# A change to a kernel

A Trainium2 kernel in Tile. Each change is traced through the code before it is run; then its result is given, and at the end why.

## The inputs

From the reference program:

~~~python
D_MODEL = 1024
BATCH = 1
SEQ = 2048
DEPTH = 1
GRID_W = 64
N_HEADS = 8
N_KV_HEADS = 2
HEAD_DIM = 64
GQA_GROUP = N_HEADS // N_KV_HEADS
ATTN_WIDTH = N_HEADS * HEAD_DIM
KV_WIDTH = N_KV_HEADS * HEAD_DIM
LRU_WIDTH = D_MODEL - ATTN_WIDTH
LRU_BLOCKS = 8
LRU_BLOCK = LRU_WIDTH // LRU_BLOCKS
LRU_C = 8.0
LRU_CONV_W = 4
D_FF = 3 * D_MODEL
FFN_CONV_W = 3
Q_BLOCK = 128
ROPE_THETA = 10000.0
EPS = 1e-6
IN_WIDTH = ATTN_WIDTH + 2 * KV_WIDTH + 2 * LRU_WIDTH
kernel_name = "hymba_attn_rglru_convffn_encoder"
_drawn_inputs = setup_inputs
def setup_inputs(seed: int = 0) -> dict:
    key = jax.random.key(seed)
    ks = jax.random.split(key, 32)
    f32 = jnp.float32
    def nrm(k, shape, scale):
        return jax.random.normal(k, shape, f32) * scale
    def gain(k, shape):
        return 1.0 + 0.02 * jax.random.normal(k, shape, f32)
    def lam_init(k):
        u = jax.random.uniform(k, (DEPTH, LRU_WIDTH), f32, 0.9, 0.999)
        a = u ** (1.0 / LRU_C)
        return jnp.log(a) - jnp.log1p(-a)
    L = DEPTH
    return {
        "x": jax.random.normal(ks[0], (BATCH, SEQ, D_MODEL), f32),
        "norm1_g": gain(ks[1], (L, D_MODEL)),
        "w_in": nrm(ks[2], (L, D_MODEL, IN_WIDTH), D_MODEL ** -0.5),
        "q_norm_g": gain(ks[3], (L, HEAD_DIM)),
        "k_norm_g": gain(ks[4], (L, HEAD_DIM)),
        "lru_conv_w": nrm(ks[5], (L, LRU_CONV_W, LRU_WIDTH), LRU_CONV_W ** -0.5),
        "lru_conv_b": nrm(ks[6], (L, LRU_WIDTH), 0.01),
        "wa_f": nrm(ks[7], (L, LRU_BLOCKS, LRU_BLOCK, LRU_BLOCK), LRU_BLOCK ** -0.5),
        "ba_f": nrm(ks[8], (L, LRU_BLOCKS, LRU_BLOCK), 0.01),
        "wx_f": nrm(ks[9], (L, LRU_BLOCKS, LRU_BLOCK, LRU_BLOCK), LRU_BLOCK ** -0.5),
        "bx_f": nrm(ks[10], (L, LRU_BLOCKS, LRU_BLOCK), 0.01),
        "lam_f": lam_init(ks[11]),
        "wa_b": nrm(ks[12], (L, LRU_BLOCKS, LRU_BLOCK, LRU_BLOCK), LRU_BLOCK ** -0.5),
        "ba_b": nrm(ks[13], (L, LRU_BLOCKS, LRU_BLOCK), 0.01),
        "wx_b": nrm(ks[14], (L, LRU_BLOCKS, LRU_BLOCK, LRU_BLOCK), LRU_BLOCK ** -0.5),
        "bx_b": nrm(ks[15], (L, LRU_BLOCKS, LRU_BLOCK), 0.01),
        "lam_b": lam_init(ks[16]),
        "w_out": nrm(ks[17], (L, D_MODEL, D_MODEL), D_MODEL ** -0.5),
        "norm2_g": gain(ks[18], (L, D_MODEL)),
        "w_up": nrm(ks[19], (L, D_MODEL, 2 * D_FF), D_MODEL ** -0.5),
        "up_conv_w": nrm(ks[20], (L, FFN_CONV_W, 2 * D_FF), FFN_CONV_W ** -0.5),
        "up_conv_b": nrm(ks[21], (L, 2 * D_FF), 0.01),
        "w_down": nrm(ks[22], (L, D_FF, D_MODEL), D_FF ** -0.5),
        "final_g": gain(ks[23], (D_MODEL,)),
    }
def setup_inputs(seed=0):
    import zlib
    import numpy as np
    out = dict(_drawn_inputs(seed))
    spreads = {}
    factors = {'norm1_g': 4.126,
     'q_norm_g': 8.0,
     'k_norm_g': 8.0,
     'ba_f': 43.027,
     'bx_f': 40.27,
     'ba_b': 47.772,
     'bx_b': 43.629,
     'norm2_g': 11.763,
     'up_conv_b': 22.38,
     'final_g': 8.447}
    for name, (base, spread) in spreads.items():
        noise = np.random.default_rng([zlib.crc32(name.encode()), seed]).standard_normal(out[name].shape)
        drawn = base * np.exp(spread * noise) if base else spread * noise
        out[name] = __import__('jax').numpy.asarray(drawn.astype(out[name].dtype))
    for name, factor in factors.items():
        out[name] = (out[name] * factor).astype(out[name].dtype)
    return out
~~~

## The kernel

This version passes the check below. Parts that the changes do not touch are left out, as marked.

~~~python
import math
from contextlib import ExitStack
import numpy as np
import concourse.bass as bass
import concourse.tile as tile
from concourse import mybir
from concourse._compat import with_exitstack
F32 = mybir.dt.float32
F32R = mybir.dt.float32r
BF16 = mybir.dt.bfloat16
I32 = mybir.dt.int32
AF = mybir.ActivationFunctionType
ALU = mybir.AluOpType
AX = mybir.AxisListType
PSUM = bass.MemoryType.PSUM
DRAM = bass.MemoryType.DRAM
S = 2048
D = 1024
KT = 8
NB = 4
# ... lines 21 to 23 left out
CT = 4
FT = 24
# ... lines 26 to 32 left out
def advance(g, n):
    for _ in range(n):
        next(g, None)
def tail_part(g, n):
    for _ in range(n):
        next(g, None)
        yield
def chain(*gens):
    for g in gens:
        yield from g
def run_all(*streams):
    live = [[g, 0, n] for g, n in streams if g is not None]
    while live:
        live.sort(key=lambda s: (s[1] + 1) / s[2])
        s = live[0]
        try:
            next(s[0])
            s[1] += 1
        except StopIteration:
            live.remove(s)
@with_exitstack
def block_kernel(ctx, tc, x, g1, wqkv, wxy, qkg, rope, cw, cb, wg, bg, lam, w_out, g2,
                 w_up, ucw, ucb, w_down, gf, ident, out):
    nc = tc.nc
    ACT, DVE, POOL, PE, SP = nc.scalar, nc.vector, nc.gpsimd, nc.tensor, nc.sync
    def dma(out, in_):
        SP.dma_start(out=raw_bits(out), in_=raw_bits(in_))
    const = ctx.enter_context(tc.tile_pool(name="const", bufs=1))
    dram = ctx.enter_context(tc.tile_pool(name="dram", bufs=1, space=DRAM))
    def load_const(name, shape, src):
        t = const.tile(shape, F32, name=name)
        dma(out=t, in_=src)
        return t
    qhi_d = [dram.tile([H * HD, 512], F32R, name=f"qhi_d{c}") for c in range(NB)]
    qlo_d = [dram.tile([H * HD, 512], F32R, name=f"qlo_d{c}") for c in range(NB)]
    khi_d = [dram.tile([128, 512], F32R, name=f"khi_d{c}") for c in range(NB)]
    klo_d = [dram.tile([128, 512], F32R, name=f"klo_d{c}") for c in range(NB)]
    v_d = [dram.tile([128, 4, KV, 128], F32R, name=f"v_d{c}") for c in range(NB)]
    lru_d = [dram.tile([128, 4, S], F32, name=f"lru_d{ct}") for ct in range(CT)]
    o_d = [dram.tile([4, 128, 512], F32, name=f"o_d{c}") for c in range(NB)]
    sig_d = dram.tile([NB * 4, 2, 512], F32, name="sig_d")
    rin_d = dram.tile([NB * 4, 2, 512], F32, name="rin_d")
    x1_d = [dram.tile([4, 128, D], F32, name=f"x1_d{c}") for c in range(NB)]
    h2_d = [dram.tile([128, 2, D], F32R, name=f"h2_d{k}") for k in range(KT)]
    def rsqrt(pool, ss, n, scale, tag):
        v = pool.tile([128, n], F32, tag=f"{tag}v", name=f"{tag}v")
        y = pool.tile([128, n], F32, tag=f"{tag}y", name=f"{tag}y")
        t = pool.tile([128, n], F32, tag=f"{tag}t", name=f"{tag}t")
# ... lines 81 to 87 stand in the diff
        return y
    def split(hi, lo, src, e_hi, e_lo):
        if e_hi is ACT:
            ACT.activation(out=hi, in_=src, func=AF.Copy)
        elif e_hi is POOL:
            POOL.tensor_scalar(hi, src, 1.0, 1.0, ALU.mult, ALU.mult)
# ... lines 94 to 106 stand in the diff
            yield
    with tc.manual_schedule():
        idn = load_const("idn", [128, 128], ident)
        g1_s = load_const("g1_s", [128, KT], g1)
        g2_s = load_const("g2_s", [128, KT], g2)
        rstd1 = const.tile([128, 16], F32, name="rstd1")
        edge = const.tile([128, 2 * KT], F32R, name="edge")
        def opener(stack, side="left"):
            def pool(name, bufs, **kw):
                return stack.enter_context(tc.tile_pool(name=name, bufs=bufs, side=side, **kw))
            return pool
        ph1 = ExitStack()
        pool = opener(ph1)
        hp = pool("hp", 9)
        xp = pool("xp", 4)
        ps_t = pool("ps_t", 2, space=PSUM)
        ps_g = pool("ps_g", 2, space=PSUM)
        phr = ExitStack()
        pool = opener(phr, "right")
        lw = pool("l_w", 1)
# ... lines 127 to 132 stand in the diff
            for r in range(4):
# ... lines 134 to 140 stand in the diff
                    for r in (r0, r0 + 1):
                        junk = t2p.tile([128, D], BF16, tag="gy", name="junk")
                        ACT.activation(out=junk, in_=xt[b][r], func=AF.Square, accum_out=ss[:, r - r0:r - r0 + 1])
                        yield
# ... lines 145 to 160 stand in the diff
        bg_s = lw.tile([128, 4, CT], F32, name="bg_s")
        cw_s = lw.tile([128, CT, 4], F32, name="cw_s")
        cb_s = lw.tile([128, CT], F32, name="cb_s")
        lam_s = lw.tile([128, 2 * CT], F32, name="lam_s")
        w8 = lw.tile([128, 2 * CT], F32, name="w8")
        w8n = lw.tile([128, 2 * CT], F32, name="w8n")
        st = lw.tile([128, CT], F32, name="st")
        def decay():
            a1 = t1.tile([128, 2 * CT], F32, name="la")
            y = t1.tile([128, 2 * CT], F32, name="ly")
            z = t1.tile([128, 2 * CT], F32, name="lz")
            q = t1.tile([128, 2 * CT], F32, name="lq")
            DVE.tensor_scalar(a1, lam_s, -1.0, None, ALU.mult)
            DVE.tensor_tensor(out=a1, in0=a1, in1=lam_s, op=ALU.min)
            ACT.activation(out=y, in_=a1, func=AF.Exp)
            DVE.tensor_scalar(z, y, 2.0, None, ALU.add)
            DVE.reciprocal(out=z, in_=z)
            DVE.tensor_tensor(out=z, in0=z, in1=y, op=ALU.mult)
            DVE.tensor_tensor(out=q, in0=z, in1=z, op=ALU.mult)
            DVE.tensor_scalar(y, q, 1.0 / 17, 1.0 / 15, ALU.mult, ALU.add)
            for c in (13, 11, 9, 7, 5, 3, 1):
                DVE.tensor_tensor(out=y, in0=y, in1=q, op=ALU.mult)
                DVE.tensor_scalar(y, y, 1.0 / c, None, ALU.add)
            DVE.tensor_tensor(out=y, in0=y, in1=z, op=ALU.mult)
            DVE.tensor_scalar(a1, lam_s, -1.0, 0.0, ALU.mult, ALU.max)
            DVE.scalar_tensor_tensor(out=y, in0=y, scalar=2.0, in1=a1, op0=ALU.mult, op1=ALU.add)
            DVE.tensor_scalar(w8, y, 8.0, None, ALU.mult)
            DVE.tensor_scalar(w8n, y, -8.0, None, ALU.mult)
        xr = {}
        def lru(s, e, b):
            n = e - s
            o = s - 512 * b + 4
            for c0 in range(0, CT, 2):
                rt, it, xcs = {}, {}, {}
                for ct in (c0, c0 + 1):
                    xc = t1.tile([128, 512], F32, tag=f"xc{ct % 2}", name="xc")
                    xcs[ct] = xc
                    src = lambda j: xr[b, ct][:, o + j - 2:o + j - 2 + n]
                    POOL.tensor_scalar(xc[:, 0:n], src(0), cw_s[:, ct, 0:1], cb_s[:, ct:ct + 1], ALU.mult, ALU.add)
                    for j in range(1, 4):
                        DVE.scalar_tensor_tensor(out=xc[:, 0:n], in0=src(j), scalar=cw_s[:, ct, j:j + 1],
                                                 in1=xc[:, 0:n], op0=ALU.mult, op1=ALU.add)
                    yield
                for _ in range(6):
                    yield
                for ct in (c0, c0 + 1):
                    for g in range(4):
                        ps = ps_g.tile([128, 512], F32, tag="pg", name="pg")
                        PE.matmul(ps[:, 0:n], lhsT=wg_s[:, g, ct, :], rhs=xcs[ct][:, 0:n], start=True, stop=True)
                        d = t1.tile([128, 512], F32, tag=f"g{g}{ct % 2}", name="gate")
                        ACT.activation(out=d[:, 0:n], in_=ps[:, 0:n], func=AF.Sigmoid, bias=bg_s[:, g, ct:ct + 1])
                        (rt if g % 2 == 0 else it)[ct, g // 2] = d
                        if g % 2:
# ... lines 214 to 327 stand in the diff
            phz = ExitStack()
            ps_q = pool("a_pq", 2, space=PSUM)
            ps_k = pool("a_pk", 2, space=PSUM)
# ... lines 331 to 343 stand in the diff
                tab = s1.tile([128, 2, 2, 4, HD], F32, tag="tab", name="tab")
                for i in range(2):
                    gcos = qkg_s[:, i:i + 1, :].to_broadcast([128, 4, HD])
                    POOL.tensor_tensor(out=tab[:, i, 0], in0=cs[:, 0], in1=gcos, op=ALU.mult)
                    for o in range(2):
                        gs = qkg_s[:, i:i + 1, 32 * (1 - o):32 * (1 - o) + 32].to_broadcast([128, 4, 32])
                        POOL.tensor_tensor(out=tab[:, i, 1, :, 32 * o:32 * o + 32],
                                           in0=cs[:, 1, :, 32 * o:32 * o + 32], in1=gs, op=ALU.mult)
                return tab
            def rope_rows(z, y, tab, i, nh):
                DVE.tensor_tensor(out=z, in0=z, in1=y.to_broadcast([128, nh, HD]), op=ALU.mult)
                t2 = sp_.tile([128, nh, HD], F32, tag="sq", name="t2")
# ... lines 356 to 358 left out
                POOL.tensor_tensor(out=t2.rearrange("p h (o d) -> p h o d", o=2), in0=zs,
                                   in1=sin.to_broadcast([128, nh, 2, 32]), op=ALU.mult)
                DVE.tensor_tensor(out=z, in0=z, in1=cos.to_broadcast([128, nh, HD]), op=ALU.mult)
                DVE.tensor_tensor(out=z, in0=z, in1=t2, op=ALU.add)
            zq_t, zk_t = {}, {}
            def kv_proj(b):
                zk_t[b] = s1.tile([128, 4, 128], F32, tag="zk", name="zk_s")
                ssk = sp_.tile([128, 8], F32, tag="ssk", name="ssk")
                vhl = s1.tile([128, 4, KV, 128], F32R, tag="vhl", name="vhl")
                for r in range(4):
                    rows = slice(r * 128, (r + 1) * 128)
                    ps = ps_k.tile([128, 256], F32, tag="zk", name="zk")
# ... lines 371 to 378 stand in the diff
                    DVE.tensor_reduce(out=ssk[:, r * 2:r * 2 + 2],
                                      in_=sq[:, 0:128].rearrange("p (h d) -> p h d", d=HD), axis=AX.X, op=ALU.add)
                    ACT.activation(out=zk_t[b][:, r, :], in_=ps[:, 0:128], func=AF.Copy)
                    vps = ps[:, 128:256].rearrange("p (g d) -> p g d", d=HD)
                    ACT.activation(out=vhl[:, r, :, 64:128], in_=vps, func=AF.Copy)
                    DVE.tensor_tensor(out=vhl[:, r, :, 0:64], in0=vps, in1=f32(vhl[:, r, :, 64:128]), op=ALU.subtract)
                    yield
                dma(out=v_d[b], in_=vhl)
                zk_t[b, "y"] = rsqrt(sp_, ssk, 8, 1.0 / HD, "r8")
            def to_dram(zs, hi_d, lo_d):
                tp = ps_t.tile([128, 512], F32, tag="tp", name="tz")
                for r in range(4):
                    PE.transpose(tp[:, r * 128:(r + 1) * 128], zs[r], idn)
                th = sp_.tile([128, 512], F32R, tag="th", name="th")
                tl = sp_.tile([128, 512], F32R, tag="tl", name="tl")
                split(th, tl, tp, ACT, DVE)
                dma(out=hi_d, in_=th)
                dma(out=lo_d, in_=tl)
            def k_post(b, tab):
                y = zk_t[b, "y"].rearrange("p (r h o) -> p r h o", r=4, o=1)
                for r in range(4):
                    z = zk_t[b][:, r, :].rearrange("p (h d) -> p h d", d=HD)
                    rope_rows(z, y[:, r], (tab[:, 1, 0, r, :], tab[:, 1, 1, r, :]), 1, 2)
                    yield
                to_dram([zk_t[b][:, r, :] for r in range(4)], khi_d[b], klo_d[b])
                yield
            def q_proj(b):
                ssq = sp_.tile([128, 32], F32, tag="ssq", name="ssq")
                zq_t[b] = []
                for r in range(4):
                    rows = slice(r * 128, (r + 1) * 128)
                    ps = ps_q.tile([128, 512], F32, tag="zq", name="zq")
# ... lines 411 to 418 stand in the diff
                    sq = sp_.tile([128, 512], F32, tag="sq", name="sq")
# ... lines 420 to 426 stand in the diff
                zq_t[b, "y"] = rsqrt(sp_, ssq, 32, 1.0 / HD, "r32")
            def q_post(b, tab):
                y = zq_t[b, "y"].rearrange("p (r h o) -> p r h o", r=4, o=1)
                for r in range(4):
                    z = zq_t[b][r].rearrange("p (h d) -> p h d", d=HD)
                    rope_rows(z, y[:, r], (tab[:, 0, 0, r, :], tab[:, 0, 1, r, :]), 0, 8)
                    yield
                for p in range(4):
                    to_dram([zq_t[b][r][:, p * 128:(p + 1) * 128] for r in range(4)],
                            qhi_d[b][p * 128:(p + 1) * 128, :], qlo_d[b][p * 128:(p + 1) * 128, :])
                    yield
            tabs = {}
            def load_kv(b):
                cols = slice(b * 512, (b + 1) * 512)
                for g in range(KV):
                    dma(out=ka[g][0:64, cols], in_=khi_d[b][g * 64:(g + 1) * 64, :])
# ... lines 443 to 452 stand in the diff
            zps.append(opener(phz, "right")("a_z2", 4))
            ka = [kvp.tile([128, S], F32R, name=f"ka{g}") for g in range(KV)]
            kb = [kvp.tile([65, S], F32R, name=f"kb{g}") for g in range(KV)]
            vt = kvp.tile([128, 16, KV, 130], F32R, name="vt")
# ... lines 457 to 477 stand in the diff
        wop = pool("d_w", 1)
        lp = pool("d_l", 2)
        mlp = pool("d_ml", 2)
        mp = pool("d_m", 2)
        wo_hi = wop.tile([128, KT, D], F32R, name="wo_hi")
        wo_lo = wop.tile([128, KT, D], F32R, name="wo_lo")
        stb = wop.tile([128, CT], F32, name="stb")
        def split_wo():
            for k in range(KT):
                raw = lp.tile([128, D], F32, tag="l", name="raw")
                dma(out=raw, in_=w_out[:, k, :])
                for j in range(4):
                    cols = slice(j * 256, j * 256 + 256)
                    split(wo_hi[:, k, cols], wo_lo[:, k, cols], raw[:, cols], POOL, POOL)
                    yield
        mix = {}
        def mix_lru(v):
            cols = slice(v * 256, (v + 1) * 256)
            def load(ct):
                t = lp.tile([128, 4, 256], F32, tag="l", name="l")
                dma(out=t, in_=lru_d[ct][:, :, cols])
# ... lines 499 to 501 left out
            for ct in range(CT):
                a, bq, hf, gy = (ld[ct][:, i, :] for i in range(4))
                hb = lp.tile([128, 256], F32, tag="hb", name="hb")
                DVE.tensor_tensor_scan(out=hb[:, ::-1], data0=a[:, ::-1], data1=bq[:, ::-1],
                                       initial=0.0 if v == 2 * NB - 1 else stb[:, ct:ct + 1],
# ... lines 507 to 511 left out
                lo = mlp.tile([128, 256], F32R, tag=f"ml{ct}", name="ml")
# ... lines 513 to 517 left out
        def mix_att(v):
# ... lines 519 to 522 left out
            for p in range(4):
                o = o4[:, p, :]
                hi = mp.tile([128, 256], F32R, tag=f"mh{p}", name="mh")
                lo = mp.tile([128, 256], F32R, tag=f"ml{p}", name="ml")
# ... lines 527 to 529 left out
        with ExitStack() as ph:
# ... lines 531 to 537 left out
            ps_mx = pool("c_pmx", 1, space=PSUM)
            ps_s = pool("c_ps", 3, space=PSUM)
# ... lines 540 to 557 left out
            for i in range(2):
                POOL.memset(zz[i], 0.0)
            POOL.memset(ones, 0.0)
            POOL.memset(ones[:, 64:65], 1.0)
            POOL.memset(f32(ones_r), 0.0)
            POOL.memset(f32(ones_r[:, 64:65]), 1.0)
# ... lines 564 to 567 left out
            def max_step(s):
                u, i = divmod(s, 16)
                if u >= NU:
                    return
                qt, kc = divmod(i, 4)
# ... lines 573 to 579 stand in the diff
                if i == 15:
                    DVE.tensor_reduce(out=zz[u % 2][:, :, 64:65], in_=mxt.pop(u), axis=AX.X, op=ALU.max, negate=True)
            def max_row(u):
                if u >= NU:
                    return
                pb[u] = ps = ps_b.tile([65, 512], F32, tag="b", name="b")
                for qt in range(4):
                    PE.transpose(ps[0:65, qt * 128:(qt + 1) * 128], zz[u % 2][:, qt, :], idn)
                ACT.activation(out=qb[u][64:65, :], in_=ps[64:65, :], func=AF.Copy)
            sps, probs, acc, pa, pb, pair = {}, {}, {}, {}, {}, {}
            def score(s):
# ... lines 591 to 595 left out
                ps = ps_s.tile([128, 512], F32, tag="s", name="s")
                PE.matmul(ps, lhsT=ka[g][:, keys], rhs=qa[u], start=True, stop=False)
                PE.matmul(ps, lhsT=kb[g][:, keys], rhs=qb[u], start=False, stop=True)
                sps[s] = ps
            def prob(s):
                if s >= 16 * NU:
                    return
                ps = sps.pop(s)
# ... lines 604 to 626 left out
            def finish(u):
# ... lines 628 to 635 left out
                rows = slice(half * 64, half * 64 + 64)
# ... lines 637 to 702 left out
        with ExitStack() as ph:
# ... lines 704 to 707 left out
            ps_t = pool("d_pt", 2, space=PSUM)
            ps_m = pool("d_pm", 3, space=PSUM)
            h2 = {1: [h2p.tile([128, 2, HALO], F32R, tag=f"h{k}", name="h2") for k in range(KT)]}
            NV = 2 * NB
            xt, x1t = {}, {}
            def load_x(n):
                if n >= 0:
                    xt[n] = xp.tile([128, D], F32, tag="x", name="x_t")
                    dma(out=xt[n], in_=x[n * 128:(n + 1) * 128, :])
            def emit_out(v):
                ss = sp_.tile([128, 2], F32, tag="ss", name="ss")
                x1t[v] = []
                for r in range(2):
                    n0 = 2 * v + 1 - r
                    rows = slice((1 - r) * 128, (2 - r) * 128)
                    ps = [ps_m.tile([128, 512], F32, tag="po", name="po") for _ in range(2)]
                    x1 = xt.pop(n0)
                    for i in range(2):
                        n = 0
                        for k in (4, 5, 6, 7, 0, 1, 2, 3):
                            hi, lo = mix[v, k]
# ... lines 729 to 744 left out
            def emit_h2(v):
                src = x1t.pop(v)
                for k0 in range(0, KT, 2):
                    tp = ps_t.tile([128, 2, 256], F32, tag="tp", name="tp")
# ... lines 749 to 752 left out
                    if v < 4:
                        st_ = hs.tile([128, 2, 2, 256], F32R, tag="st", name="st")
                    for j in range(2):
                        k = k0 + j
                        if v >= 4:
                            hi, lo = (h2[1][k][:, e, 1 + (v - 4) * 256:257 + (v - 4) * 256] for e in range(2))
                        else:
                            hi, lo = st_[:, j, 0, :], st_[:, j, 1, :]
                        ACT.activation(out=hi, in_=tp[:, j], func=AF.Copy, scale=g2_s[:, k:k + 1])
                        DVE.scalar_tensor_tensor(out=lo, in0=tp[:, j], scalar=g2_s[:, k:k + 1], in1=f32(hi),
                                                 op0=ALU.mult, op1=ALU.subtract)
                        for e, t in enumerate((hi, lo)):
                            if v == 4:
                                POOL.tensor_scalar(edge[:, 2 * k + e:2 * k + e + 1], f32(t[:, 0:1]), 1.0, 1.0, ALU.mult, ALU.mult)
                            if v == 3:
                                POOL.tensor_scalar(h2[1][k][:, e, 0:1], f32(t[:, 255:256]), 1.0, 1.0, ALU.mult, ALU.mult)
# ... lines 769 to 771 left out
            for k in range(KT):
                POOL.memset(f32(h2[1][k][:, :, HALO - 1:HALO]), 0.0)
            for n in (15, 14, 13):
                load_x(n)
            for v in range(NV - 1, -1, -1):
                out_ = emit_out(v)
# ... lines 778 to 789 stand in the diff
                if v == NV - 1:
                    load_x(2 * v - 1)
            run_all((emit_h2(0), 4))
        phw.close()
        with ExitStack() as ph:
            pool = opener(ph)
            rawp = pool("e_raw", 3)
# ... lines 797 to 804 left out
            ps_u = pool("e_pu", 1, space=PSUM)
            ps_d = pool("e_pd", 2, space=PSUM)
# ... lines 807 to 811 left out
            def load_w(i):
                if i >= len(steps):
                    return
                f = steps[i][1]
                wts[i] = []
                for t in (f, FT + f):
                    raw = rawp.tile([128, KT, 128], F32, tag="raw", name="raw")
                    dma(out=raw, in_=w_up[t])
                    hi = wup.tile([128, KT, 128], F32R, tag=f"uh{t // FT}", name="uh")
                    lo = wup.tile([128, KT, 128], F32R, tag=f"ul{t // FT}", name="ul")
                    split(hi, lo, raw, POOL if i else ACT, POOL if i else DVE)
                    wts[i].append((hi, lo))
            def load_wd(i):
# ... lines 825 to 827 left out
                raw = rawp.tile([128, D], F32, tag="raw", name="raw")
                dma(out=raw, in_=w_down[f])
                hi = wdp.tile([128, D], F32R, tag="dh", name="dh")
                lo = wdp.tile([128, D], F32R, tag="dl", name="dl")
# ... lines 832 to 847 left out
            def down(i, r):
# ... lines 849 to 851 left out
                rows = slice(r * 128, (r + 1) * 128)
                d = daccs[h][r]
                for j in range(2):
                    cols = slice(j * 512, (j + 1) * 512)
                    ps = ps_d.tile([128, 512], F32, tag="d", name="d")
# ... lines 857 to 868 left out
            def up(i, t):
                h, f = steps[i]
                whi, wlo = wts[i][t]
                ps = ps_u.tile([128, 3, 512], F32, tag=f"u{t}", name="pu")
# ... lines 873 to 964 left out
def kernel(**inputs):
# ... lines 966 to 970 left out
    AW, KW, LW = 512, 128, 512
# ... lines 972 to 974 left out
    wqkv = ktile(np.concatenate([heads(w[:, :AW]), heads(w[:, AW:AW + KW]), w[:, AW + KW:AW + 2 * KW]], 1))
    wxy = w[:, AW + 2 * KW:].reshape(KT, 128, 2 * CT, 128).transpose(2, 1, 0, 3)
    wg = np.zeros((128, 4, CT, 128), np.float32)
    bg = np.zeros((128, 4, CT), np.float32)
    for g, (m, bias) in enumerate((("wa_f", "ba_f"), ("wx_f", "bx_f"), ("wa_b", "ba_b"), ("wx_b", "bx_b"))):
        for ct in range(CT):
# ... lines 981 to 1007 left out
    for name, v in arrays.items():
        v = np.ascontiguousarray(v)
        feed[f"in_{name}"] = v
        args.append(nc.dram_tensor(f"in_{name}", v.shape, mybir.dt.from_np(v.dtype), kind="ExternalInput").ap())
    args.append(nc.dram_tensor("out_0", (S, D), F32, kind="ExternalOutput").ap())
# ... lines 1013 to 1016 left out
~~~

## The check

Each version is built for the chip and then run in the instruction-level simulator with its race detector on. The run must end, and the outputs must be finite and agree with the reference within bounds. A version can fail by a data race, a semaphore race, a deadlock, NaN or inf, wrong values, a read of memory that it has not written, or a refusal by the build. The simulator fills memory that was never written with NaN and refuses most reads of bytes that still belong to an earlier tile. Tile gives a tile its slot at its first write; tiles of one tag take their slots in the order in which the code first writes them, while other ready work may be reordered; a deadlock over slots is found when the kernel is built.

## Change 1, to the kernel above

~~~diff
--- before.py
+++ after.py
@@ -81,7 +81,7 @@
         DVE.tensor_scalar(v, ss, scale, EPS, ALU.mult, ALU.add)
         DVE.tensor_scalar(t.bitcast(I32), v.bitcast(I32), 1, None, ALU.arith_shift_right)
         DVE.tensor_scalar(y.bitcast(I32), t.bitcast(I32), -1, 0x5F3759DF, ALU.mult, ALU.add)
-        for _ in range(4):
+        for _ in range(3):
             DVE.tensor_tensor(out=t, in0=y, in1=y, op=ALU.mult)
             DVE.scalar_tensor_tensor(out=t, in0=t, scalar=-0.5, in1=v, op0=ALU.mult, op1=ALU.mult)
             DVE.scalar_tensor_tensor(out=y, in0=t, scalar=1.5, in1=y, op0=ALU.add, op1=ALU.mult)
@@ -94,13 +94,16 @@
         else:
             DVE.tensor_copy(hi, src)
         e_lo.tensor_tensor(out=lo, in0=src, in1=f32(hi), op=ALU.subtract)
-    def transposed_split(ps_pool, src, g, dst):
+    def transposed_split(ps_pool, src, g, dst, e_hi):
         for k in range(KT):
             tp = ps_pool.tile([128, 512], F32, tag="tp", name="tp")
             for r in range(4):
                 PE.transpose(tp[:, r * 128:(r + 1) * 128], src[r][:, k * 128:(k + 1) * 128], idn)
             hi, lo, done = dst(k)
-            ACT.activation(out=hi, in_=tp, func=AF.Copy, scale=g[:, k:k + 1])
+            if e_hi is ACT:
+                ACT.activation(out=hi, in_=tp, func=AF.Copy, scale=g[:, k:k + 1])
+            else:
+                DVE.tensor_scalar(hi, tp, g[:, k:k + 1], None, ALU.mult)
             DVE.scalar_tensor_tensor(out=lo, in0=tp, scalar=g[:, k:k + 1], in1=f32(hi), op0=ALU.mult, op1=ALU.subtract)
             if done:
                 done()
@@ -127,6 +130,9 @@
         xrp = pool("l_xr", 6)
         t1 = pool("l_t1", 1)
         t2p = pool("l_t2", 2)
+        rawp = pool("b_raw", 2)
+        phy = ExitStack()
+        wyp = opener(phy, "right")("b_wy", 1)
         xt, hT = {}, {}
         def load_x(b):
             xt[b] = []
@@ -134,7 +140,7 @@
                 t = xp.tile([128, D], F32, tag="x", name="x_t")
                 dma(out=t, in_=x[(b * 4 + r) * 128:(b * 4 + r + 1) * 128, :])
                 xt[b].append(t)
-        def prep(b, first):
+        def prep(b, first, eng):
             for r0 in (0, 2):
                 if first:
                     ss = t2p.tile([128, 2], F32, tag="ss", name="ss")
@@ -145,16 +151,16 @@
                     y = rsqrt(t2p, ss, 2, 1.0 / D, "r2")
                     DVE.tensor_copy(rstd1[:, b * 4 + r0:b * 4 + r0 + 2], y)
                 for r in (r0, r0 + 1):
-                    POOL.tensor_scalar(xt[b][r], xt[b][r], rstd1[:, b * 4 + r:b * 4 + r + 1], 1.0, ALU.mult, ALU.mult)
-                    yield
-        def trans(b, after):
+                    eng.tensor_scalar(xt[b][r], xt[b][r], rstd1[:, b * 4 + r:b * 4 + r + 1], 1.0, ALU.mult, ALU.mult)
+                    yield
+        def trans(b, after, e_hi):
             hT[b] = []
             def dst(k):
                 hi = hp.tile([128, 512], F32R, tag="hi", name="h_hi")
                 lo = hp.tile([128, 512], F32R, tag="lo", name="h_lo")
                 hT[b].append((hi, lo))
                 return hi, lo, None
-            yield from transposed_split(ps_t, xt.pop(b), g1_s, dst)
+            yield from transposed_split(ps_t, xt.pop(b), g1_s, dst, e_hi)
             if after is not None:
                 load_x(after)
         wg_s = lw.tile([128, 4, CT, 128], F32, name="wg_s")
@@ -214,114 +220,135 @@
                             POOL.tensor_tensor(out=d[:, 0:n], in0=d[:, 0:n], in1=xcs[ct][:, 0:n], op=ALU.mult)
                         yield
                 us = {}
-                for ct in (c0, c0 + 1):
-                    for dr in range(2):
-                        r = rt[ct, dr]
-                        u = t1.tile([128, 512], F32, tag=f"u{dr}{ct % 2}", name="u")
-                        sq = t2p.tile([128, 512], F32, tag="sq", name="sq")
-                        w = dr * CT + ct
-                        ACT.activation(out=u[:, 0:n], in_=r[:, 0:n], func=AF.Tanh, scale=w8[:, w:w + 1])
-                        ACT.activation(out=r[:, 0:n], in_=r[:, 0:n], func=AF.Exp, scale=w8n[:, w:w + 1])
-                        DVE.tensor_tensor(out=sq[:, 0:n], in0=r[:, 0:n], in1=r[:, 0:n], op=ALU.mult)
-                        DVE.scalar_tensor_tensor(out=u[:, 0:n], in0=sq[:, 0:n], scalar=1.0, in1=u[:, 0:n],
-                                                 op0=ALU.add, op1=ALU.mult)
-                        us[ct, dr] = u
-                        yield
-                for ct in (c0, c0 + 1):
-                    for dr in range(2):
-                        u = us[ct, dr]
-                        ACT.activation(out=u[:, 0:n], in_=u[:, 0:n], func=AF.Sqrt)
-                        if dr == 0 and s == 0:
-                            DVE.memset(u[:, 0:1], 1.0)
-                        if dr == 1 and e == S:
-                            DVE.memset(u[:, n - 1:n], 1.0)
-                        i = it[ct, dr]
-                        DVE.tensor_tensor(out=i[:, 0:n], in0=i[:, 0:n], in1=u[:, 0:n], op=ALU.mult)
-                        if dr == 0:
-                            hf = t2p.tile([128, 512], F32, tag="hf", name="hf")
-                            DVE.tensor_tensor_scan(out=hf[:, 0:n], data0=rt[ct, 0][:, 0:n], data1=i[:, 0:n],
-                                                   initial=0.0 if s == 0 else st[:, ct:ct + 1],
-                                                   op0=ALU.mult, op1=ALU.add)
-                            if e < S:
-                                DVE.tensor_copy(st[:, ct:ct + 1], hf[:, n - 1:n])
-                            dma(out=lru_d[ct][:, 2, s:e], in_=hf[:, 0:n])
-                        else:
-                            dma(out=lru_d[ct][:, 0, s:e], in_=rt[ct, 1][:, 0:n])
-                            dma(out=lru_d[ct][:, 1, s:e], in_=i[:, 0:n])
-                        yield
+                both = [(ct, dr) for ct in (c0, c0 + 1) for dr in range(2)]
+                for ct, dr in both:
+                    r, w = rt[ct, dr], dr * CT + ct
+                    u = us[ct, dr] = t1.tile([128, 512], F32, tag=f"u{dr}{ct % 2}", name="u")
+                    ACT.activation(out=u[:, 0:n], in_=r[:, 0:n], func=AF.Tanh, scale=w8[:, w:w + 1])
+                    ACT.activation(out=r[:, 0:n], in_=r[:, 0:n], func=AF.Exp, scale=w8n[:, w:w + 1])
+                    yield
+                yield
+                yield
+                for ct, dr in both:
+                    r, u = rt[ct, dr], us[ct, dr]
+                    sq = t2p.tile([128, 512], F32, tag="sq", name="sq")
+                    DVE.tensor_tensor(out=sq[:, 0:n], in0=r[:, 0:n], in1=r[:, 0:n], op=ALU.mult)
+                    DVE.scalar_tensor_tensor(out=u[:, 0:n], in0=sq[:, 0:n], scalar=1.0, in1=u[:, 0:n],
+                                             op0=ALU.add, op1=ALU.mult)
+                    yield
+                yield
+                for ct, dr in both:
+                    u = us[ct, dr]
+                    ACT.activation(out=u[:, 0:n], in_=u[:, 0:n], func=AF.Sqrt)
+                yield
+                yield
+                yield
+                for ct, dr in both:
+                    u, i = us[ct, dr], it[ct, dr]
+                    if dr == 0 and s == 0:
+                        DVE.memset(u[:, 0:1], 1.0)
+                    if dr == 1 and e == S:
+                        DVE.memset(u[:, n - 1:n], 1.0)
+                    DVE.tensor_tensor(out=i[:, 0:n], in0=i[:, 0:n], in1=u[:, 0:n], op=ALU.mult)
+                    if dr == 0:
+                        hf = t2p.tile([128, 512], F32, tag="hf", name="hf")
+                        DVE.tensor_tensor_scan(out=hf[:, 0:n], data0=rt[ct, 0][:, 0:n], data1=i[:, 0:n],
+                                               initial=0.0 if s == 0 else st[:, ct:ct + 1],
+                                               op0=ALU.mult, op1=ALU.add)
+                        if e < S:
+                            DVE.tensor_copy(st[:, ct:ct + 1], hf[:, n - 1:n])
+                        dma(out=lru_d[ct][:, 2, s:e], in_=hf[:, 0:n])
+                    else:
+                        dma(out=lru_d[ct][:, 0, s:e], in_=rt[ct, 1][:, 0:n])
+                        dma(out=lru_d[ct][:, 1, s:e], in_=i[:, 0:n])
+                    yield
         pieces = {0: [(0, 510)], 1: [(510, 1022)], 2: [(1022, 1534)], 3: [(1534, 1790), (1790, 2048)]}
         def lru_of(b):
             for s, e in pieces[b]:
                 yield from lru(s, e, b)
-        with ExitStack() as ph:
-            pool = opener(ph)
-            wp = pool("b_w", 1)
-            rawp = pool("b_raw", 2)
-            ps_m = pool("b_pm", 4, space=PSUM)
-            wx = {}
-            def load_w(ct):
-                raw = rawp.tile([128, KT, 128], F32, tag="raw", name="raw")
-                dma(out=raw, in_=wxy[ct])
-                hi = wp.tile([128, KT, 128], F32R, name=f"wx_hi{ct}")
-                lo = wp.tile([128, KT, 128], F32R, name=f"wx_lo{ct}")
-                split(hi, lo, raw, POOL if ct > 3 else ACT, POOL if ct > 3 else DVE)
-                wx[ct] = hi, lo
-            def project(b, ct):
-                w_hi, w_lo = wx[ct]
-                ps = ps_m.tile([128, 512], F32, tag="pm", name="pm")
-                n = 0
-                for k in range(KT):
-                    hi, lo = hT[b][k]
-                    for lh, rh in ((w_hi, hi), (w_hi, lo), (w_lo, hi)):
-                        PE.matmul(ps, lhsT=lh[:, k, :], rhs=rh, start=n == 0, stop=n == 23)
-                        n += 1
-                    if k % 2:
-                        yield
-                if ct < CT:
-                    t = xrp.tile([128, 517], F32, tag="xr", name="xr")
-                    xr[b, ct] = t
-                    if b == 0:
-                        POOL.memset(t[:, 0:4], 0.0)
-                    else:
-                        POOL.tensor_scalar(t[:, 0:4], xr[b - 1, ct][:, 512:516], 1.0, 1.0, ALU.mult, ALU.mult)
-                    if b == NB - 1:
-                        POOL.memset(t[:, 516:517], 0.0)
-                    ACT.activation(out=t[:, 4:516], in_=ps, func=AF.Copy)
+        phm = ExitStack()
+        ps_m = opener(phm)("b_pm", 4, space=PSUM)
+        phx = ExitStack()
+        wxp = opener(phx)("b_wx", 1)
+        wx = {}
+        def load_w(ct, e_hi=POOL, e_lo=POOL):
+            raw = rawp.tile([128, KT, 128], F32, tag="raw", name="raw")
+            dma(out=raw, in_=wxy[ct])
+            wp = wxp if ct < CT else wyp
+            hi = wp.tile([128, KT, 128], F32R, name=f"wx_hi{ct}")
+            lo = wp.tile([128, KT, 128], F32R, name=f"wx_lo{ct}")
+            split(hi, lo, raw, e_hi, e_lo)
+            wx[ct] = hi, lo
+        def project(b, ct):
+            w_hi, w_lo = wx[ct]
+            ps = ps_m.tile([128, 512], F32, tag="pm", name="pm")
+            n = 0
+            for k in range(KT):
+                hi, lo = hT[b][k]
+                for lh, rh in ((w_hi, hi), (w_hi, lo), (w_lo, hi)):
+                    PE.matmul(ps, lhsT=lh[:, k, :], rhs=rh, start=n == 0, stop=n == 23)
+                    n += 1
+                if k % 2 and k < 7:
+                    yield
+            return ps
+        def emit_xr(b):
+            for ct in range(CT):
+                ps = yield from project(b, ct)
+                t = xrp.tile([128, 517], F32, tag="xr", name="xr")
+                xr[b, ct] = t
+                if b == 0:
+                    POOL.memset(t[:, 0:4], 0.0)
                 else:
-                    gy = t2p.tile([128, 512], F32, tag="gy", name="gy")
-                    ACT.activation(out=gy, in_=ps, func=AF.Gelu_apprx_tanh)
-                    dma(out=lru_d[ct - CT][:, 3, b * 512:(b + 1) * 512], in_=gy)
-                yield
-            def emit_xr(b):
-                for ct in range(CT):
-                    yield from project(b, ct)
-            def emit_yr(b):
-                for ct in range(CT):
-                    yield from project(b, CT + ct)
-            load_x(0)
-            load_w(0)
-            load_w(1)
-            for t, src in ((cw_s, cw), (cb_s, cb), (lam_s, lam), (bg_s, bg)):
-                dma(out=t, in_=src)
-            run_all((chain(prep(0, True), trans(0, None)), 16))
-            for ct in range(2, CT):
-                load_w(ct)
-            dma(out=wg_s, in_=wg)
-            load_x(1)
-            for ct in range(CT, 2 * CT):
-                load_w(ct)
-            decay()
-            run_all((emit_xr(0), 20))
-            for b in range(NB - 1):
-                run_all((chain(emit_yr(b), trans(b + 1, (2, 3, 2)[b]), emit_xr(b + 1)), 48), (prep(b + 1, True), 20),
-                        (lru_of(b), 48))
-            tail = lru_of(NB - 1)
-            run_all((emit_yr(NB - 1), 20), (tail_part(tail, 40), 40), (prep(2, False), 8))
+                    POOL.tensor_scalar(t[:, 0:4], xr[b - 1, ct][:, 512:516], 1.0, 1.0, ALU.mult, ALU.mult)
+                if b == NB - 1:
+                    POOL.memset(t[:, 516:517], 0.0)
+                ACT.activation(out=t[:, 4:516], in_=ps, func=AF.Copy)
+                yield
+        def emit_yr(b):
+            got = []
+            for ct in range(CT):
+                ps = yield from project(b, CT + ct)
+                got.append(ps)
+                yield
+            for ct in range(CT):
+                gy = t2p.tile([128, 512], F32, tag="gy", name="gy")
+                ACT.activation(out=gy, in_=got[ct], func=AF.Gelu_apprx_tanh)
+                dma(out=lru_d[ct][:, 3, b * 512:(b + 1) * 512], in_=gy)
+        load_x(0)
+        load_w(0, ACT, DVE)
+        load_w(1, POOL, POOL)
+        for t, src in ((cw_s, cw), (cb_s, cb), (lam_s, lam), (bg_s, bg)):
+            dma(out=t, in_=src)
+        run_all((chain(prep(0, True, DVE), trans(0, None, DVE)), 16))
+        load_w(2, ACT, DVE)
+        load_w(3, ACT, DVE)
+        dma(out=wg_s, in_=wg)
+        load_x(1)
+        for ct in range(CT, 2 * CT):
+            load_w(ct)
+        decay()
+        run_all((emit_xr(0), 16))
+        for b in range(NB - 1):
+            run_all((chain(emit_yr(b), trans(b + 1, (2, 3, 2)[b], DVE), emit_xr(b + 1)), 40),
+                    (prep(b + 1, True, POOL), 20), (lru_of(b), 74))
+        phx.close()
+        wqp = opener(phx)("a_wq", 1)
+        wq_hi = wqp.tile([128, KT, 512], F32R, name="wq_hi")
+        wq_lo = wqp.tile([128, KT, 512], F32R, name="wq_lo")
+        def load_wq():
+            for k in range(0, KT, 2):
+                raw = rawp.tile([128, 2, 512], F32, tag="raw", name="raw")
+                dma(out=raw, in_=wqkv[:, k:k + 2, 0:512])
+                split(wq_hi[:, k:k + 2, :], wq_lo[:, k:k + 2, :], raw, POOL, POOL)
+                yield
+        tail = lru_of(NB - 1)
+        run_all((emit_yr(NB - 1), 16), (tail_part(tail, 62), 62), (prep(2, False, POOL), 8), (load_wq(), 4))
+        phy.close()
+        phm.close()
         phk = ExitStack()
         with ExitStack() as ph:
             pool = opener(ph)
             wp = pool("a_w", 1)
-            rawp = pool("a_raw", 1)
             s1 = pool("a_s1", 1)
             sp_ = pool("a_s", 2)
             zps = [pool("a_z", 4)]
@@ -331,13 +358,12 @@
             qkg_s = wp.tile([128, 2, HD], F32, name="qkg_s")
             dma(out=qkg_s, in_=qkg)
             DVE.tensor_scalar(qkg_s[:, 0, :], qkg_s[:, 0, :], HD ** -0.5, None, ALU.mult)
-            w_hi = wp.tile([128, KT, 768], F32R, name="w_hi")
-            w_lo = wp.tile([128, KT, 768], F32R, name="w_lo")
-            for c0, c1 in ((512, 768), (0, 256), (256, 512)):
-                for k0 in range(0, KT, 4):
-                    raw = rawp.tile([128, 4, 256], F32, tag="raw", name="raw")
-                    dma(out=raw, in_=wqkv[:, k0:k0 + 4, c0:c1])
-                    split(w_hi[:, k0:k0 + 4, c0:c1], w_lo[:, k0:k0 + 4, c0:c1], raw, DVE if c0 == 512 else ACT, DVE)
+            wk_hi = wp.tile([128, KT, 256], F32R, name="wk_hi")
+            wk_lo = wp.tile([128, KT, 256], F32R, name="wk_lo")
+            for k0 in range(0, KT, 4):
+                raw = rawp.tile([128, 4, 256], F32, tag="raw", name="raw")
+                dma(out=raw, in_=wqkv[:, k0:k0 + 4, 512:768])
+                split(wk_hi[:, k0:k0 + 4, :], wk_lo[:, k0:k0 + 4, :], raw, POOL, POOL)
             def tables(b):
                 cs = s1.tile([128, 2, 4, HD], F32, tag="cs", name="cs")
                 dma(out=cs, in_=rope[:, :, b * 4:b * 4 + 4, :])
@@ -371,8 +397,8 @@
                     n = 0
                     for k in range(KT):
                         hi, lo = hT[b][k]
-                        for lh, rh in ((hi, w_hi), (hi, w_lo), (lo, w_hi)):
-                            PE.matmul(ps, lhsT=lh[:, rows], rhs=rh[:, k, 512:768], start=n == 0, stop=n == 23)
+                        for lh, rh in ((hi, wk_hi), (hi, wk_lo), (lo, wk_hi)):
+                            PE.matmul(ps, lhsT=lh[:, rows], rhs=rh[:, k, :], start=n == 0, stop=n == 23)
                             n += 1
                     sq = sp_.tile([128, 512], F32, tag="sq", name="sq")
                     ACT.activation(out=sq[:, 0:128], in_=ps[:, 0:128], func=AF.Square)
@@ -411,8 +437,8 @@
                     n = 0
                     for k in range(KT):
                         hi, lo = hT[b][k]
-                        for lh, rh in ((hi, w_hi), (hi, w_lo), (lo, w_hi)):
-                            PE.matmul(ps, lhsT=lh[:, rows], rhs=rh[:, k, 0:512], start=n == 0, stop=n == 23)
+                        for lh, rh in ((hi, wq_hi), (hi, wq_lo), (lo, wq_hi)):
+                            PE.matmul(ps, lhsT=lh[:, rows], rhs=rh[:, k, :], start=n == 0, stop=n == 23)
                             n += 1
                         if k % 2 and k < 7:
                             yield
@@ -420,7 +446,7 @@
                     ACT.activation(out=sq, in_=ps, func=AF.Square)
                     DVE.tensor_reduce(out=ssq[:, r * 8:r * 8 + 8], in_=sq.rearrange("p (h d) -> p h d", d=HD),
                                       axis=AX.X, op=ALU.add)
-                    z = zps[b % 2 if len(zps) > 1 else 0].tile([128, 512], F32, tag="zq", name="zq_s")
+                    z = zps[1 - b % 2].tile([128, 512], F32, tag="zq", name="zq_s")
                     ACT.activation(out=z, in_=ps, func=AF.Copy)
                     zq_t[b].append(z)
                     yield
@@ -443,10 +469,10 @@
                     dma(out=ka[g][64:128, cols], in_=klo_d[b][g * 64:(g + 1) * 64, :])
                     dma(out=kb[g][0:64, cols], in_=khi_d[b][g * 64:(g + 1) * 64, :])
                 dma(out=vt[:, b * 4:(b + 1) * 4, :, 0:128], in_=v_d[b])
-            run_all((q_proj(3), 16), (tail_part(tail, 36), 36))
+            run_all((q_proj(3), 16), (tail_part(tail, 60), 60))
+            run_all((kv_proj(3), 4), (tail, 28))
+            run_all((trans(2, 1, ACT), 8))
             tabs[3] = tables(3)
-            run_all((kv_proj(3), 4), (tail, 20))
-            run_all((chain(trans(2, 1), k_post(3, tabs[3])), 13), (q_post(3, tabs[3]), 8))
             phr.close()
             rpool = opener(phk, "right")
             kvp = rpool("c_kv", 1)
@@ -457,21 +483,21 @@
             for g in range(KV):
                 POOL.memset(f32(kb[g][64:65, :]), 1.0)
             POOL.memset(f32(vt[:, :, :, 128:130]), 1.0)
-            load_kv(3)
-            kpost = None
             for b in (2, 1, 0):
-                run_all((q_proj(b), 16), (chain(kpost, qtr) if kpost else None, 9), (prep(b - 1, False) if b else None, 4))
-                if kpost:
-                    load_kv(b + 1)
+                post = chain(k_post(b + 1, tabs[b + 1]), q_post(b + 1, tabs[b + 1]))
+                run_all((q_proj(b), 16), (post, 13), (prep(b - 1, False, POOL) if b else None, 4))
+                load_kv(b + 1)
                 tabs[b] = tables(b)
-                qp_ = q_post(b, tabs[b])
-                run_all((chain(kv_proj(b), trans(b - 1, b - 2 if b > 1 else None)) if b else kv_proj(b), 12),
-                        (tail_part(qp_, 4), 4 if b else 12))
-                kpost, qtr = k_post(b, tabs[b]), qp_
-            run_all((kpost, 5))
+                if b:
+                    run_all((kv_proj(b), 4))
+                    run_all((trans(b - 1, b - 2 if b > 1 else None, ACT), 8))
+            qp_ = q_post(0, tabs[0])
+            run_all((kv_proj(0), 4), (tail_part(qp_, 4), 4))
+            run_all((k_post(0, tabs[0]), 5))
             load_kv(0)
-            run_all((qtr, 4))
+            run_all((qp_, 4))
             phz.close()
+        phx.close()
         ph1.close()
         phw = ExitStack()
         pool = opener(phw)
@@ -573,7 +599,10 @@
                 kc = 3 - kc
                 if i == 0:
                     mxt[u] = ap_.tile([128, 4, 4], F32, tag="mxt", name="mxt")
-                ps = ps_mx.tile([128, 512], F32, tag="mx", name="mx")
+                if s < 16 and s % 4:
+                    ps = ps_s.tile([128, 512], F32, tag="s", name="mx")
+                else:
+                    ps = ps_mx.tile([128, 512], F32, tag="mx", name="mx")
                 PE.matmul(ps, lhsT=qa[u][:, qt * 128:(qt + 1) * 128], rhs=ka[group(u)][:, kc * 512:(kc + 1) * 512],
                           start=True, stop=True)
                 DVE.tensor_reduce(out=mxt[u][:, qt, kc:kc + 1], in_=ps, axis=AX.X, op=ALU.max)
@@ -778,12 +807,15 @@
                 nxt = chain(mix_lru(v - 1), mix_att(v - 1)) if v else None
                 if v:
                     next(nxt)
-                advance(out_, 6)
+                advance(out_, 4)
+                if v:
+                    advance(nxt, 2)
+                advance(out_, 2)
                 h2_ = emit_h2(v + 1) if v + 1 < NV else None
                 run_all((h2_, 4), (tail_part(out_, 4), 4))
                 if v < NV - 1:
                     load_x(2 * v - 1)
-                run_all((nxt, 9), (tail_part(out_, 7), 7))
+                run_all((nxt, 7), (tail_part(out_, 6), 6))
                 for _ in out_:
                     pass
                 load_x(2 * v - 2)
~~~

### Trace

1. The diff, in order:
 - `rsqrt`: four Newton steps become three.
 - `transposed_split`, `trans`, `prep`: engine arguments; DVE may write `hi` from the PSUM tile `tp`.
 - `b_raw` (2 slots) moves into `phr` on the right; `b_wy` is opened above it.
 - `lru`: the Tanh/Exp, square, Sqrt and scan loops are separated; tags are unchanged.
 - `load_w`, `project`, `emit_xr`, `emit_yr`: weights divided over `b_wx`/`b_wy`; the four `pm` banks of `emit_yr` are held until four Gelus.
 - `a_wq` replaces `b_wx`; `load_wq` fills it during the tail; `wk_hi`/`wk_lo` hold 256 columns.
 - Attention projections: new order, `zps[1 - b % 2]`, later `k_post`/`q_post`/`load_kv`.
 - `max_step`: some `mx` tiles come from `ps_s`, tag `s`.
 - Output phase: `nxt` advances two steps earlier.

2. Are three Newton steps enough? The constant 0x5F3759DF starts within about 3.4e-2. Each step maps e to about 1.5e²: 1.8e-3, then 4.7e-6, then about 3e-11, which is below fp32 rounding. The fourth step changed only last bits, and the scale of `ss` does not matter because the error is relative.

3. Is the new `hi` write legal? `DVE.tensor_scalar(hi, tp, g[:, k:k + 1], None, ALU.mult)` has one PSUM tensor input, a [128,1] scalar in SBUF and a 4-byte SBUF output. The Trainium skill's PSUM page allows VectorE to read PSUM. `lo` then subtracts that same `hi`, so the pair still sums to the product. `prep` and `load_wq` give POOL only SBUF operands.

4. Is `xt` scaled before `trans` reads it? `prep(first=True)` yields 8 times: per `r0`, two Squares and two scalings. Its eighth `next` has key 8/20 = 0.400. `project` yields at k = 1, 3, 5, so with the yield after it a projection takes 4 steps and `emit_yr` 16. The transpose first appears in the chain's 17th `next`, key 17/40 = 0.425. All eight scaling or statistic steps come first. In the later loop `prep(b - 1, ...)` finishes in the `run_all` before `trans(b - 1)`.

5. Can `emit_yr` starve on PSUM? `ps_t` 2, `ps_g` 2 and `ps_m` 4 make 8 banks. `got` takes exactly four `pm` tiles; each waits only for evacuations emitted earlier. The 17th `next` emits four Gelus, and the next `pm` tile is taken by `emit_xr` after that. `gy` has two slots and each tile is consumed at once by its DMA. For b = 3 the last `next`, ending in StopIteration, emits the Gelus before `phm.close()`. The value of `yield from project` is the returned `ps`.

6. Are live `xr` or `hT` tiles displaced? `xr` has 6 slots; `xr[b+1,2]` displaces `xr[b,0]`, allocated near chain step 36 of 40. The `lru` stream, weight 74, is then around step 66, while the convolutions reading `xr[b,0]` and `xr[b,1]` are its first two steps. `xr[b,2]` is displaced only by `xr[b+2,0]`, a round later. `hT` has 9 slots; `emit_yr(b)` entirely precedes `trans(b+1)`. For b = 3 both `q_proj(3)` and `kv_proj(3)` precede `trans(2, 1, ACT)`, and for b = 2, 1 `kv_proj(b)` precedes `trans(b - 1)`.

7. Does the separated `lru` keep its data flow? Each (ct, dr) has its own `u` tag and its own gate tag. Exp overwrites `r` before `sq` reads it; Sqrt follows `(sq+1)*u`; the boundary memset follows Sqrt; the scan reads `rt` and `i`. Steps per `c0` are 2+6+8+4+2+4+1+3+4 = 34, so 68 per piece and 136 for b = 3. The tail takes 62, then 60, then the remaining 14 inside `(tail, 28)`, all before `phr.close()`.

8. Space in the attention phase with `phr` open, bytes per partition. Left: const 704, `hp` 36864, `xp` 16384, `a_wq` 32768, `a_w` 16896, `a_s1` 12288, `a_s` 13568, `a_z` 8192, total 137664. Right, small tiles at 32 bytes: `l_w` 8480, `l_xr` 12480, `l_t1` 28800, `l_t2` 12544, `b_raw` 8192, total 70496. The sum is 208160, against about 208 KiB; about 4,700 remain. The change costs 4 KiB here (8 KiB of `b_raw` against 4 KiB of `a_raw`). The projection phase sums to 189984, and after `phr.close()` `c_kv` (49408) and `a_z2` (8192) are less than `phr` was.

9. Pool order. Right: `phy` lies above `b_raw` and closes first. Left SBUF: `b_wx` closes, `a_wq` takes its place, then `a_w` and the rest; they exit before `phx.close()` and `ph1.close()`. `phm.close()` frees PSUM `b_pm` while the later-opened SBUF pool `a_wq` stays open. Within PSUM `b_pm` is the newest pool, and within SBUF `a_wq` is the top. No printed line shows one stack across both spaces. `wx_hi0` to `wx_hi3` are last read by `emit_xr(3)`, emitted before the reuse, so the new writes have earlier accessors to wait on.

10. Attention order by hand. q_proj(3) uses `zps[0]`, the only entry then. b = 2 uses `zps[1]` while `q_post(3)` reads `zps[0]`; b = 1 uses 0, b = 0 uses 1. `tab` and `zk` have one slot: `tables(b)` and `kv_proj(b)` come after the post of b+1 is exhausted. `r32y` has two slots, for b+1 and b. `load_kv(3)` follows `k_post(3)` and `kv_proj(3)`'s write of `v_d[3]`. At the end `k_post(0)` precedes `load_kv(0)`, and `qp_` is drained. `wq` is complete because `load_wq` is exhausted in its `run_all`; `wk` is loaded before `kv_proj(3)`. PSUM is `ps_t`, `ps_g`, `ps_q`, `ps_k`, 2 each: 8 banks.

11. Could `max_step` take a bank from a live score? Only s < 16 uses tag `s`, all of unit 0. `score` of unit 0 needs `qb[0]`, whose row 64 comes from `max_row(0)` after step 15. No score tile can be live then, and each `mx` tile is reduced in the same call. Both shapes are one bank.

12. Output phase: `nxt` previously also ran beside the last steps of `out_`, so `mix[v-1, k]` already coexisted with `mix[v, k]` in two-slot tags. The `load_x` calls still follow ten steps of `out_`, and the final loop drains it. Lines 507 to 511 are left out; the printed lines show no new overlap of tiles.

13. Weighing: the riskiest new accesses are the transposes of `xt[b+1]`, closed by keys 0.400 and 0.425, and the SBUF total, closed with about 4,700 bytes to spare. The mixed-space close of `phm` is the remaining uncertainty. The forecast is a pass.

Verdict before the run: it passes the check (chance of passing: 83 in 100).

### Result

The version passed the check.

## Why change 1 passed

A near version deadlocked:

~~~text
DeadlockException: Deadlock detected!
Tile zq_s_3046 (needed by I-3047, InstActivation from kernel.py::450) is waiting for a slot of tag 'zq' of pool 'a_z' (bufs=4); all of that tag's slots are held by zq_s_2478, zq_s_2558, zq_s_2624, zq_s_2702.
Tile zq_3106 (needed by I-3107, InstMatmult from kernel.py::441) is waiting for a slot of tag 'zq' (without tag= or offset=, a tile's tag is its name) of pool 'a_pq' (bufs=2); all of that tag's slots are held by zq_3003, zq_3054.
If the tiles on a line above must be live at the same time, raise bufs= for their tag or give some of them another tag.
  line 1045, in kernel: with tile.TileContext(nc) as tc:
~~~

From that version to this one:

~~~diff
--- before.py
+++ after.py
@@ -447,5 +447,5 @@
                     DVE.tensor_reduce(out=ssq[:, r * 8:r * 8 + 8], in_=sq.rearrange("p (h d) -> p h d", d=HD),
                                       axis=AX.X, op=ALU.add)
-                    z = zps[b % 2 if len(zps) > 1 else 0].tile([128, 512], F32, tag="zq", name="zq_s")
+                    z = zps[1 - b % 2].tile([128, 512], F32, tag="zq", name="zq_s")
                     ACT.activation(out=z, in_=ps, func=AF.Copy)
                     zq_t[b].append(z)
~~~

The fragile place is the overlap of `q_proj(b)` with the post-processing of block b+1, which is new for b = 2 and longer than before for b = 1 and 0:

`post = chain(k_post(b + 1, tabs[b + 1]), q_post(b + 1, tabs[b + 1]))`

All four `zq_s` tiles of block b+1 stay live until the last `to_dram` of `q_post(b + 1)`, because each of its four calls transposes columns from all four. The line `z = zps[1 - b % 2].tile(...)` gives blocks 3, 2, 1, 0 the pools `a_z`, `a_z2`, `a_z`, `a_z2`, so neighbours never share slots.

The near version kept `zps[b % 2 if len(zps) > 1 else 0]`. Block 3 found one pool and took `a_z`; block 2, with `a_z2` appended, has index 0 and took `a_z` again. The message names `zq_s_3046` waiting on `a_z` with four `zq_s` holders, which are block 3's: no other block had written a tile in that pool before. The copy that would free a `ps_q` bank then stalls, so `zq_3106` waits in `a_pq`. The releasing transposes are emitted later: the first copy falls in step 4 of 16, the last transposes in step 13 of 13.

The kernel before the change used the same index safely: it exhausted `q_post(3, tabs[3])` before calling `q_proj(2)`.

The rule, from the check above and the message: a tile takes its slot at first write, and a cycle over slots is refused at build.

The trace in hindsight. The forecast was right. Step 10 decided it: it traced pool 0 for block 3, pool 1 for block 2, 0 for 1 and 1 for 0, against `q_post` of the block above. It did not follow the cycle that a shared pool would cause. The byte sums of step 8 recount to 208160, with about 4,700 left. The doubt of step 9, closing PSUM `b_pm` while `a_wq` stays open, is settled for the build. Steps 11 and 12 rested partly on left-out lines for the calling order of `max_step` and for `mix_lru`; the pass shows no fault there. Timing on a chip: not run.

To carry over. When a consumer is moved to run beside the next block's producer, list which pool each block's tiles take, including a first block allocated before a second pool exists, and check that neighbouring blocks differ.
